# A change to a kernel

A Trainium2 kernel in Tile. Each change is traced through the code before it is run; then its result is given, and at the end why.

## The inputs

From the reference program:

~~~python
D_MODEL = 1024
BATCH = 1
SEQ = 1024
DEPTH = 1
DEC_BATCH = 8
DEC_SEQ = 8
PAST_LEN = 8192
PAGE_SIZE = 128
MIX_WIDTH = D_MODEL // 2
HEAD_SIZE = 64
N_HEADS = MIX_WIDTH // HEAD_SIZE
D_DECAY_LORA = 64
D_AAA_LORA = 64
D_MV_LORA = 32
D_GATE_LORA = 128
POOL_WIDTH = D_MODEL // 2
POOL_WINDOWS = (2, 4, 8, 16)
N_POOL_GROUPS = len(POOL_WINDOWS)
POOL_GROUP = POOL_WIDTH // N_POOL_GROUPS
POOL_BUF = max(POOL_WINDOWS) - 1
D_FF = 4 * D_MODEL
N_BRANCHES = 2
RWKV_COLS = 3 * MIX_WIDTH + D_DECAY_LORA + D_AAA_LORA + D_GATE_LORA
IN_COLS = RWKV_COLS + POOL_WIDTH + N_BRANCHES * D_MODEL
RWKV_SPLITS = (MIX_WIDTH, 2 * MIX_WIDTH, 3 * MIX_WIDTH,
               3 * MIX_WIDTH + D_DECAY_LORA, 3 * MIX_WIDTH + D_DECAY_LORA + D_AAA_LORA)
NORM_EPS = 1e-6
GN_EPS = 64e-5
kernel_name = "rwkv7_pool_gated_hybrid_step"
V_NAMES = ("v0", "v1", "v2")
~~~

The reference program's inputs, by name, type and shape:

~~~text
x_prompt: float32 [1, 1024, 1024]
x_sample: float32 [8, 8, 1024]
state_shift: float32 [1, 8, 1792]
state_pool: float32 [1, 8, 15, 512]
state_wkv: float32 [1, 8, 8, 64, 64]
c_prompt: float32 [1, 1024]
c_sample: float32 [8, 1024]
w_ada_mix: float32 [1, 1024, 3072]
b_ada_mix: float32 [1, 3072]
norm_mix: float32 [1, 1024]
w_in: float32 [1, 1024, 4352]
mu_shift: float32 [1, 1792]
w0: float32 [1, 512]
w2: float32 [1, 64, 512]
a0: float32 [1, 512]
a2: float32 [1, 64, 512]
g2: float32 [1, 128, 512]
v0: float32 [0, 512]
v1: float32 [0, 512, 32]
v2: float32 [0, 32, 512]
k_k: float32 [1, 512]
k_a: float32 [1, 512]
r_k: float32 [1, 8, 64]
ln_w: float32 [1, 512]
ln_b: float32 [1, 512]
pool_w: float32 [1, 4, 128, 128]
pool_scale: float32 [1, 512]
w_br_rwkv: float32 [1, 512, 1024]
w_br_pool: float32 [1, 512, 1024]
w_out: float32 [1, 1024, 1024]
w_ada_mlp: float32 [1, 1024, 3072]
b_ada_mlp: float32 [1, 3072]
norm_mlp: float32 [1, 1024]
w_ff1: float32 [1, 1024, 4096]
w_ff2: float32 [1, 4096, 1024]
norm_final: float32 [1024]
~~~

## The kernel

This version passes the check below. Parts that the changes do not touch are left out, as marked.

~~~python
import heapq
import math
from contextlib import ExitStack
import numpy as np
import concourse.bass as bass
import concourse.tile as tile
from concourse import mybir
F32 = mybir.dt.float32
F32R = mybir.dt.float32r
BF16 = mybir.dt.bfloat16
AF = mybir.ActivationFunctionType
ALU = mybir.AluOpType
AX = mybir.AxisListType
PSUM = bass.MemoryType.PSUM
DRAM = bass.MemoryType.DRAM
P = 128
# ... lines 17 to 20 left out
NT = NPR + NSEQ * TS
CH = [(0, 364), (364, 362), (726, 362)]
WINS = (2, 4, 8, 16)
HC = 0.5 * math.exp(-0.5)
NORM_EPS = 1e-6
GN_EPS = 64e-5
KK_EPS = 1e-12
PC = {}
_n = 0
for _name, _w in (("mu", 14), ("w0", 4), ("a0", 4), ("k_k", 4), ("k_a", 4), ("r_k", 4), ("ln_w", 4), ("ln_b", 4),
                  ("pool_scale", 4), ("norm_mix", 8), ("norm_mlp", 8), ("norm_final", 8), ("b_mix", 24), ("b_mlp", 24)):
    PC[_name] = _n
    _n += _w
NPAR = _n
# ... lines 35 to 41 stand in the diff
def const_table():
    t = np.zeros((P, NKC), np.float32)
    def put(name, a):
        o, w = KC[name]
        t[:, o:o + w] = a
    r = np.arange(P)[:, None]
    put("ident", np.eye(P))
    put("bones", (r // 64) == (np.arange(P)[None] // 64))
    i = r % 64
    j = np.arange(64)[None]
    put("strict", i < j)
    put("incl", i <= j)
    put("strict8", (i < j) & (i // 8 == j // 8))
    put("incl8", (i <= j) & (i // 8 == j // 8))
    put("qm", (i // 8) == np.arange(8)[None])
    put("icnt", 1.0 / (np.arange(16)[None] + 1.0))
    t[:, KC["one0"][0]] = 1.0
    put("par", (r % 2) == np.arange(2)[None])
    j = np.arange(32)[None]
    put("m16", (r % 32 < 16) & (j >= 16))
# ... lines 62 to 67 stand in the diff
    OVER = {"vector": 80, "scalar": 95}
    def __init__(self, pace):
        self.pace, self.on = pace, False
        self.busy = {"vector": [], "scalar": [], "gpsimd": [], "sync": []}
        self.seen, self.slots, self.table = {}, {}, 0
        self.ledger = Ledger()
        self.line = None
    def row(self, tc):
        for line in self.line.values():
            for a, b in zip(line, line[1:]):
                tc.add_manual_dep(b, a.name, mybir.DependencyInfo(mybir.DependencyClass.NoSync, mybir.DependencyReason.DATA), reason="order")
        self.line = None
    def region(self, ap):
        w = ap.ap[0][0] or 1
        p0, lo = ap.offset // w, ap.offset % w
        return p0, p0 + ap.ap[0][1], lo, lo + sum(st * (n - 1) for st, n in ap.ap[1:]) + 1
    def touch(self, ap, reads):
        p0, p1, lo, hi = self.region(ap)
        t = self.slots.get(ap.tensor.name, (0.0,))[0]
        for (a, b, c, d), x in self.seen.get(ap.tensor.name, {}).items():
            if a < p1 and p0 < b and c < hi and lo < d:
# ... lines 89 to 118 left out
    def op(self, eng, name, a, kw):
        aps = [x for x in list(a) + list(kw.values()) if hasattr(x, "tensor")]
        out, ins = aps[0], aps[1:]
        n = math.prod(out.shape[1:])
        if "dma" in name:
            t = max([self.pace.t, self.touch(out, False)] + [self.touch(x, True) for x in ins])
            t += 2000 + out.shape[0] * n * 4 / 220 if out.shape[0] <= P else 4000
        else:
            m = max([n] + [math.prod(x.shape[1:]) for x in ins])
# ... lines 128 to 134 left out
            elif name == "reciprocal":
# ... lines 136 to 149 left out
class Ledger:
# ... lines 151 to 155 left out
    def begin(self):
        self.base = {k: len(names) for k, (_, names) in self.ring.items()}
    def tile(self, name, key, bufs):
        self.home[name] = key
        self.ring.setdefault(key, (bufs, []))[1].append(name)
    def cost(self, eng, op, out, ins, a):
        n = math.prod(out.shape[1:])
        m = max([n] + [math.prod(x.shape[1:]) for x in ins])
        full = [x for x in ins if math.prod(x.shape[1:]) > 1]
# ... lines 165 to 171 left out
        if op == "reciprocal":
            return 100 + 6.3 * n
        if op == "transpose":
            return 711 * n / 512 if out.shape[0] == 64 or bass.MemoryType.PSUM in str(ins[0].space) else 1080
# ... lines 176 to 181 left out
        if len(out.shape) == 2 and ins and len(ins[0].shape) == 4 and n < 460 and ins[0].shape[2] == ins[0].shape[3]:
# ... lines 183 to 186 left out
    def product(self, shape, n, dtype):
        if dtype == F32R:
            return n / 2.4 + 14
        if shape == (32, 32):
            return 22
        if max(shape) <= 64:
# ... lines 193 to 198 stand in the diff
    def region(self, ap):
        w = ap.ap[0][0] or 1
        p0, lo = ap.offset // w, ap.offset % w
        return w, p0, p0 + ap.ap[0][1], lo, lo + sum(st * (n - 1) for st, n in ap.ap[1:]) + 1
    def add(self, eng, ins, ns, out, reads, extra=0):
        i, before = len(self.ops), set()
# ... lines 205 to 217 left out
        self.ops.append((eng, ins, ns, before, [x for x in names if x in self.home], extra))
    def schedule(self):
# ... lines 220 to 222 left out
        left, after, follow = [0] * n, [[] for _ in range(n)], [[] for _ in range(n)]
        for i, (eng, _, _, before, _, _) in enumerate(ops):
# ... lines 225 to 229 left out
        for key, (bufs, names) in self.ring.items():
# ... lines 231 to 235 left out
            place.update((x, base + k - bufs) for k, x in enumerate(new))
            for x, y in zip(new, new[1:]):
# ... lines 238 to 268 left out
        for _ in range(n):
            while True:
                best = None
                if stands and left[stands[-1]] == -1:
                    i = stands[-1]
                    t, _ = clear(i)
# ... lines 275 to 287 left out
            _, _, ns, _, names, extra = ops[i]
# ... lines 289 to 357 left out
    def tile(self, *a, **kw):
        t = self.pool.tile(*a, **kw)
        if kw.get("tag"):
            self.c.ledger.tile(t.tensor.name, (id(self), kw["tag"]), kw["bufs"])
        if self.c.on and kw.get("tag") and kw["tag"] not in self.free:
            self.c.new(kw["tag"], kw["bufs"], t)
        return t
class Need:
    def __init__(self, k, aps, banks, wait, spare, slack):
        self.k, self.aps, self.banks, self.wait, self.spare, self.slack = k, aps, banks, wait, spare, slack
# ... lines 368 to 371 left out
class Room:
    wait = 0
# ... lines 374 to 379 left out
class Either:
# ... lines 381 to 389 left out
    def wait(self):
        return min([getattr(x[1], "wait", 0) for x in self.live if self.ok(x[1])] or [0])
    def __call__(self):
        return any(self.ok(x[1]) for x in self.live)
class Pace:
# ... lines 395 to 397 left out
    def run(self, back, fore=(), until=lambda: False):
# ... lines 399 to 401 left out
        while (live or busy) and not until():
            for i in sorted(live):
                r = live[i]
                if r() if callable(r) else r <= self.t:
                    since.setdefault(i, self.t)
                    if busy and not idle and not self.split() and self.t - since[i] < getattr(r, "wait", 0):
# ... lines 408 to 430 left out
class Job:
    def __init__(self, halves, begin=None, chunks=None, tags=("mm", "mm", "mm"), after=None, xs=None):
        self.halves, self.begin, self.chunks, self.tags, self.after, self.xs = halves, begin, chunks or CH, tags, after, xs
        self.hold, self.late = None, False
class Unit:
    def __init__(self, w, go, after=None):
        self.w, self.go, self.after = w, go, after
class K:
    def __init__(self, tc, io):
# ... lines 440 to 445 left out
        self.mode = None
# ... lines 447 to 450 left out
    def nm(self, s):
        self.n += 1
        return f"{s}_{self.n}"
    def par(self, name, b=0):
        c = PC[name] + b
        return self.part[:, c:c + 1]
    def kc(self, name):
        o, w = KC[name]
        return self.kct[:, o:o + w]
    def mm(self, out, lhsT, rhs, share=1.0, **kw):
        n, mode = math.prod(rhs.shape[1:]), tuple(32 if v <= 32 else 64 if v <= 64 else 128 for v in (lhsT.shape[0], math.prod(lhsT.shape[1:])))
        was = self.mode
        if mode != was:
            self.pace.t += 150 if self.clocks.on else 200
        self.mode = mode
        if self.clocks.on:
            self.pace.t = max(self.pace.t, self.clocks.ready(lhsT, rhs), self.clocks.touch(out, False) if kw.get("start") else 0.0)
        self.pace.t += n / 2.4 + 14 if rhs.dtype == F32R else self.took(n, mode) * share
        self.product(out, lhsT, rhs)
        r = self.nc.tensor.matmul(out, lhsT, rhs, **kw)
        if self.clocks.on:
            ledger = self.clocks.ledger
            ledger.add("tensor", r.ins, ledger.product(mode, n, rhs.dtype), out, [lhsT, rhs], 92 if mode != was else 0)
        return r
    def took(self, n, mode):
        if not self.clocks.on:
# ... lines 477 to 482 stand in the diff
    def product(self, out, *ins):
        if self.clocks.on:
            for x in ins:
                self.clocks.note(x, self.pace.t, True)
# ... lines 487 to 489 left out
    def need(self, *aps, banks=("w",), wait=1000, spare=300, slack=0):
        return Need(self, aps, banks, wait, spare, slack)
    def tr(self, out, in_, ident):
        if self.mode != (P, P):
            self.pace.t += 150 if self.clocks.on else 200
        self.mode = (P, P)
        if self.clocks.on:
            self.pace.t = max(self.pace.t, self.clocks.ready(in_), self.clocks.touch(out, False))
        ns = 2 * math.prod(ident.shape[1:]) / 2.4 + 3
# ... lines 499 to 510 left out
        hi = wp.tile([P, 512], F32R, tag="whi" + x, bufs=WB[1], name=self.nm("whi"))
        lo = wp.tile([P, 512], F32R, tag="wlo" + x, bufs=WB[1], name=self.nm("wlo"))
# ... lines 513 to 519 left out
        hi, lo = t[:, 0:512], t[:, 512:1024]
        nc.scalar.activation(hi, raw, AF.Copy)
        nc.vector.tensor_tensor(lo, raw, hi.bitcast(F32), op=ALU.subtract)
        return [(hi[:, q * 128:(q + 1) * 128], lo[:, q * 128:(q + 1) * 128]) for q in range(4)]
    def mm3(self, ps, w, xh, xl, first, last, **kw):
        self.mm(ps, w[0], xh, start=first, stop=False, **kw)
        self.mm(ps, w[0], xl, start=False, stop=False, **kw)
        self.mm(ps, w[1], xh, start=False, stop=last, **kw)
    def ps(self, tag):
        return self.pp.tile([P, 512], F32, tag=tag, bufs=self.pb[tag], name=self.nm(tag))
    def stream(self, jobs, order=None):
        flat = order or [(j, h) for j in jobs for h in range(len(j.halves) if isinstance(j, Job) else 1)]
        heavy = [k for k, (j, h, *qs) in enumerate(flat) if isinstance(j, Unit) or isinstance(j, Job) and (not qs or qs[0] == 0)]
        W = {}
        def load():
            if heavy:
                j, h = flat[heavy.pop(0)][:2]
                w = j.w if isinstance(j, Unit) else j.halves[h]
                W[id(j), h] = w() if callable(w) else self.weights(w)
        for _ in range(4 if self.deep else 2):
            load()
        return self.products(flat, W, load)
    def products(self, flat, W, load):
        for j, h, *qs in flat:
# ... lines 544 to 552 left out
            if h == 0 and (not qs or qs[0] == 0):
                if not j.hold:
                    j.consume = j.begin()
                j.pss = [self.ps(t) for _, t in zip(j.chunks, j.tags)]
# ... lines 557 to 591 left out
    def row(self, pool, tag, bufs, dt=F32, w=NT):
        return pool.tile([P, w], dt, tag=tag, bufs=bufs, name=self.nm(tag))
    def wt(self, over=None, dt=F32):
        t = self.row(self.p1, "wt", 5, dt)
        if over is not None and self.clocks.on:
            self.clocks.slots[t.tensor.name] = (self.clocks.last(over.tensor.name),)
        return t
# ... lines 599 to 605 left out
        nc.scalar.activation(th, c, AF.Tanh, scale=0.5)
        nc.vector.scalar_tensor_tensor(th, th, 1.0, c, op0=ALU.add, op1=ALU.mult)
        nc.vector.tensor_scalar(th, th, 0.5, None, op0=ALU.mult)
    def ada_part(self, name, g, tile_of, sb, dst, bias, blocks, gap, turn=2000, lead=0):
        nc = self.nc
        ps = self.ps("wc")
        for k2 in range(4):
# ... lines 613 to 618 left out
            for i in range(2):
                for h in range(2):
                    q = 64 * i + 32 * h
                    self.mm(ps[q:q + 32, :], self.sT[:, 2 * k2 + i, :], ws[i][:, h * 512:(h + 1) * 512], start=k2 == 0, stop=k2 == 3, tile_position=(0, q))
# ... lines 623 to 629 left out
        for i in range(4):
            self.mm(po[:, i * 18:(i + 1) * 18], sb[:, i * 128:(i + 1) * 128], self.kc("sel"), start=True, stop=True)
        b0, step = blocks[0], blocks[1] - blocks[0]
        pick = lambda t: t.rearrange("p (g h b) q -> p g h b q", h=2, b=4)[:, b0 // 8] if step == 4 else t.rearrange("p (h b) q -> p h b q", b=8)[:, 0:2, b0:b0 + 4]
        bb = pick(self.part[:, PC[bias]:PC[bias] + 24].unsqueeze(2))
# ... lines 635 to 641 left out
    def stats(self, po, t, blocks, first, last):
        for i, b in enumerate(blocks):
            m = len(blocks) if first and i == 0 else 1
            self.mm(po[:, i:i + m], t[:, b:b + 128], self.kc("one0")[:, :m], start=first and i == 0, stop=last and i == len(blocks) - 1)
    def rms(self, po, col, blocks, out, pool, gap=2000, tag="wc"):
        nc = self.nc
        k = len(blocks)
        r = self.cp.tile([P, 16], F32, tag="rt", bufs=2, name=self.nm("rt"))[:, :k]
        nc.scalar.activation(r, po[:, col:col + k], AF.Sqrt, bias=self.eps[:, 0:1], scale=1.0 / D)
        nc.vector.reciprocal(r, r)
        R = self.row(pool, "R", 1, w=(2 if pool is self.p2 else 9) * 128).rearrange("p (b j) -> p b j", j=128)
        nc.vector.tensor_copy(R[:, :k, :], r.unsqueeze(2).to_broadcast([P, k, 128]))
        yield gap
        for i in range(0, k, 4):
            m = min(4, k - i)
            ps = self.ps(tag)
            for j in range(m):
                self.tr(ps[:, j * 128:(j + 1) * 128], R[:, i + j, :], self.kc("ident"))
# ... lines 660 to 668 left out
    def spread(self, acc, tmp, out):
        nc, n = self.nc, acc.shape[1]
        hi, lo = (tmp[:, i * HALF:i * HALF + n] for i in range(2))
        self.halves(acc, hi, lo)
        yield 5000
        for c in range(0, n, HALF // 2):
            m = min(HALF // 2, n - c)
            ps = self.ps("wc")
            for i, x in enumerate((hi, lo)):
                self.mm(ps[:, :m], self.ones, x[:, c:c + m], start=i == 0, stop=i == 1)
            self.rinv(ps, m, out[:, c:c + m], 1.0 / D, 0)
    def rinv(self, ps, n, out, scale, eps):
        nc = self.nc
        nc.scalar.activation(out, ps[:, :n], AF.Sqrt, bias=self.eps[:, eps:eps + 1], scale=scale)
        for a in range(0, n, 182):
            nc.vector.reciprocal(out[:, a:min(a + 182, n)], out[:, a:min(a + 182, n)])
    def inv(self, ps, n, out, scale, eps):
        nc = self.nc
# ... lines 687 to 692 stand in the diff
    def sums(self, hi, lo):
        ps = self.ps("w")[:, :hi.shape[1]]
        for i, x in enumerate((hi, lo)):
            self.mm(ps, self.bones, x, start=i == 0, stop=i == 1)
        return ps
    def modulate(self, h, xn, g, am, kb, c0=0, n=NT, o=0):
        nc = self.nc
        m = min(n, NPR - c0)
        nc.scalar.activation(h[:, c0 - o:c0 - o + m], xn[:, c0 - o:c0 - o + m], AF.Identity, bias=am[:, kb, 0:1], scale=g[:, kb, 0:1])
# ... lines 702 to 706 left out
    def start(self, st, order):
        nc, io = self.nc, self.io
        self.am = self.cp.tile([P, 24, 9], F32, name="am")
        g = self.cp.tile([P, 8, 9], F32, name="g1")
# ... lines 711 to 715 left out
        pr, sa, N4 = slice(0, NPR), slice(NPR, NT), NT // 4
        warm = st.tile([P, 1], F32, name="warm")
        nc.scalar.activation(warm, self.eps[:, 0:1], AF.Sqrt)
        po = self.ps("w")
        xs = []
        for kb in range(8):
            x = self.row(st, "x", 8)
            nc.sync.dma_start(x, io["xT"][kb])
            xs.append(x)
            sq = self.row(st, "sq", 3)
            nc.scalar.activation(sq, x, AF.Square)
            nc.gpsimd.tensor_copy(smp[:, kb], x[:, sa])
            for i in range(4):
                self.mm(po[32 * i:32 * i + 32, :N4], even[:, :32], sq[:, i * N4:(i + 1) * N4], start=kb == 0, stop=kb == 7, tile_position=(0, 32 * i))
# ... lines 730 to 740 left out
        rb = self.row(st, "rb", 1)
        nc.scalar.activation(r, po[:, :N4], AF.Sqrt, bias=self.eps[:, 0:1], scale=32.0 / D)
        nc.vector.reciprocal(r, r)
        for i in range(4):
            ps = self.ps("mm")
            self.mm(ps[:, :N4], even[32 * i:32 * i + 32, :], r[32 * i:32 * i + 32, :], start=True, stop=True, tile_position=(32 * i, 0))
            c = slice(i * N4, (i + 1) * N4)
# ... lines 748 to 755 left out
        for i in range(2):
            ks = slice(4 * i, 4 * i + 4)
            nc.gpsimd.tensor_tensor(smp[:, ks], smp[:, ks], rb[:, sa].unsqueeze(1).to_broadcast([P, 4, 64]), op=ALU.mult)
        def scale(i):
            self.mod_scale(g, self.am, "norm_mix", 4 * i, 4 * i + 4)
        def sample(a, b):
            ks = slice(a, b)
# ... lines 763 to 766 left out
        def rows(kb):
            x, h, hi, lo = xs[kb], self.row(st, "h", 2)[:, pr], self.hh[kb], self.hl[kb]
# ... lines 769 to 779 left out
        for _ in go:
# ... lines 781 to 813 left out
        S = {}
# ... lines 815 to 847 left out
        S = {}
# ... lines 849 to 851 left out
        return Job(self.w_in(b), begin, after=lambda: nc.sync.dma_start(dst, S["th"][:, :NT]), xs=self.hx_rows)
    def pool_cols(self, g):
        nc = self.nc
        S = {}
# ... lines 856 to 868 left out
        def after():
# ... lines 870 to 876 left out
            A, B = self.row(self.pxp, "d", 1, w=PXW), S["B"]
# ... lines 878 to 888 left out
            nc.vector.tensor_tensor(zf[:, :f], s[:, 15:15 + f], self.kc("icnt")[:, :f], op=ALU.mult)
# ... lines 890 to 901 left out
    def pools(self):
        nc = self.nc
        self.pl = {}
        for g in range(4):
# ... lines 906 to 909 left out
            for c0, n in CH:
                m = min(n, NPR - c0)
                yield self.need(z[:, c0:c0 + m], plw, zs, wait=0, spare=6000)
# ... lines 913 to 916 left out
                sc = self.par("pool_scale", g)
                nc.scalar.activation(hi[:, c0:c0 + n], ps[:, :n], AF.Copy, scale=sc)
# ... lines 919 to 922 left out
    def front(self, f):
        nc, io = self.nc, self.io
        fs = slice(f * 128, (f + 1) * 128)
# ... lines 926 to 928 left out
        yield X(12)
        wa = self.wt()
        nc.sync.dma_start(wa, self.d_x[12])
        yield X(4 + f)
        k, kk = self.wt(), self.wt()
# ... lines 934 to 946 stand in the diff
            self.mm(ps[:, :n], w2a2[0:64, :], wa[0:64, c0:c0 + n], start=True, stop=True)
            nc.scalar.activation(t1[:, c0:c0 + n], ps[:, :n], AF.Tanh, bias=self.hp[:, f:f + 1], scale=0.5)
# ... lines 949 to 954 stand in the diff
        e = self.row(self.p1, "e", 1, w=1112)
        ev = e[:, :1040].rearrange("p (c j) -> p c j", j=65)
        es = e[:, 1040:1112].rearrange("p (c j) -> p c j", j=9)
        nc.gpsimd.memset(ev[:, :, 0], 1.0)
        nc.gpsimd.memset(es[:, :, 0], 1.0)
        end = self.sm.tile([P, 24], F32, tag="end", bufs=2, name=self.nm("end"))
        bk = self.p1.tile([P, NC, 2, 64], F32, tag="bk", bufs=1, name=self.nm("bk"))
        if f:
            yield lambda: ("c", f - 1, 0) in self.done
        for c0, n in FH:
            s, cs = slice(c0, c0 + n), slice(c0 // 64, (c0 + n) // 64)
            t, a, x = t1[:, s], tha[:, s], k[:, s]
            yield self.room()
            nc.vector.tensor_scalar(t, t, 1.0, None, op0=ALU.add)
            nc.vector.tensor_tensor_scan(t, self.kscan[:, :n], t, 0.0, ALU.mult, ALU.add)
            m = min(n, NPR - c0)
            nc.scalar.activation(ev[:, c0 // 64:(c0 + m) // 64, 1:65], cut(t1[:, c0:c0 + m]), AF.Exp, scale=-HC)
            if m < n:
# ... lines 973 to 979 stand in the diff
            nc.vector.tensor_tensor(cut(x), cut(x), g, op=ALU.mult)
            nc.vector.scalar_tensor_tensor(a, a, 1.0, kk[:, s], op0=ALU.add, op1=ALU.mult)
            for h, hs in enumerate(HB):
                yield self.room()
                nc.vector.tensor_tensor(bk[hs, cs, h, :], cut(x[hs]), cut(t[hs]), op=ALU.mult)
                nc.vector.scalar_tensor_tensor(bk[hs, cs, 1 - h, :], cut(a[hs]), 0.5, cut(t[hs]), op0=ALU.mult, op1=ALU.mult)
            if c0 == 0:
                yield self.room()
                self.cur = dict(bk=bk, end=end, kk=kk, r=r, ev=ev, es=es, z=self.z, qs={})
# ... lines 989 to 993 left out
        nc.vector.scalar_tensor_tensor(k, r, self.par("r_k", f), k, op0=ALU.mult, op1=ALU.mult)
        q = [self.wt(x, F32R) for x in (t1, tha)]
        self.halves(k, *q)
        v = self.wt(k)
        nc.sync.dma_start(v, self.d_x[8 + f])
        self.cur.update(q=q, v=v)
    def ra(self, d, u):
        nc, kk, r, ev, es = self.nc, d["kk"], d["r"], d["ev"], d["es"]
        C = 8 if u < 2 else 1
        cs = slice(8 * u, 8 * u + C)
        ra = self.p1.tile([P, C, 2, 64], F32, tag=f"ra{C}", bufs=2 if u < 2 else 1, name=self.nm("ra"))
        d["qs"][u] = dict(ra=ra)
        if u < 2:
            nc.vector.scalar_tensor_tensor(ra[:, :, 1, :], cut(kk[:, :NPR])[:, cs], -1.0, ev[:, cs, 0:64], op0=ALU.mult, op1=ALU.mult)
            nc.vector.tensor_tensor(ra[:, :, 0, :], cut(r[:, :NPR])[:, cs], ev[:, cs, 1:65], op=ALU.mult)
        else:
            nc.vector.scalar_tensor_tensor(cut8(ra[:, 0, 1, :]), cut8(kk[:, NPR:NT]), -1.0, es[:, :, 0:8], op0=ALU.mult, op1=ALU.mult)
# ... lines 1011 to 1017 left out
    def bonus(self, f, d):
        nc, (hi, lo), v, bv = self.nc, d["q"], d["v"], self.wt(d["kk"])
        for c0, n in CH:
            s = slice(c0, c0 + n)
            yield self.need(hi[:, s], lo[:, s], wait=0)
            nc.vector.tensor_tensor(bv[:, s], self.sums(hi[:, s], lo[:, s]), v[:, s], op=ALU.mult)
        nc.sync.dma_start(self.d_bv[f], bv)
    def unit(self, f, d, u):
        nc = self.nc
        bk, end, v, ad, ao = (d[k] for k in ("bk", "end", "v", "ad", "ao"))
        ident = self.kc("ident")
        prompt = u < 2
        c0, C = 8 * u, 8 if prompt else 1
        cs = slice(c0, c0 + C)
# ... lines 1032 to 1035 left out
        tl = lambda tag, shape, n=2: self.p1.tile([P, C] + shape, F32, tag=f"{tag}{C}", bufs=n if prompt else 1, name=self.nm(tag))
# ... lines 1037 to 1039 left out
        if prompt:
            at = Q["at"] = tl("at", [2, 64])
            ak = at[:, :, 1, :]
            rest = [uv[hs, :, 1 - h, :] for h, hs in enumerate(HB)]
            for h, hs in enumerate(HB):
                self.swap(rest[h], cut(self.d_x[8 + f][hs, c0 * 64:(c0 + C) * 64]))
            strict, incl = self.kc("strict"), self.kc("incl")
        else:
            strict, incl = self.kc("strict8"), self.kc("incl8")
            ak = Q["ak"] = tl("ak", [64])
        for a in range(0, C, 4):
            m = min(4, C - a)
            us = slice(a, a + m)
            cu = slice(c0 + a, c0 + a + m)
            yield self.need(bk[:, cu], ra[:, us], banks=("w", "w"))
            pss = [self.ps("w") for _ in HB]
# ... lines 1056 to 1083 left out
        ps = self.ps("w")
# ... lines 1085 to 1096 left out
        for a in range(0, C, 4):
            m = min(4, C - a)
            yield self.need(bh[:, a:a + m], wait=0, spare=900, slack=600)
# ... lines 1100 to 1122 left out
        nc.vector.tensor_tensor(cut32(n16), ad[:, :16, :], self.kc("m16").unsqueeze(1).to_broadcast([P, 16, 32]), op=ALU.mult)
# ... lines 1124 to 1126 left out
        at, prod, tt = layer(self.hv()), self.hv(), self.tt
# ... lines 1128 to 1149 left out
    def level(self, d):
# ... lines 1151 to 1153 left out
        at = lambda ps, g, c: ps[g, c * 32:(c + 1) * 32]
        tp = lambda g: dict(start=True, stop=True, tile_position=(g.start, g.start))
        yield self.need(n16, xd)
        ps = self.ps("w")
# ... lines 1158 to 1161 left out
        nc.vector.tensor_tensor(nd, cut32(ps), self.kc("i32").unsqueeze(1).to_broadcast([P, 16, 32]), op=ALU.add)
        yield self.need(nd, zd)
        ps = self.ps("w")
# ... lines 1165 to 1174 left out
        ps = self.ps("w")
        for c in range(16):
            for os in HB:
                lo = slice(os.start, os.start + 32)
                self.mm(ps[os.start + 32:os.start + 64, c * 32:(c + 1) * 32], ao[lo, c, :], x32[lo, c, :], start=True, stop=True,
                        tile_position=(os.start, os.start + 32))
# ... lines 1181 to 1185 left out
        ps = self.ps("w")
        for c in range(16):
            for os in HB:
                hi = slice(os.start + 32, os.start + 64)
                self.mm(ps[os.start:os.start + 32, c * 32:(c + 1) * 32], pt[hi, c, :], z[hi, c, 32:64], start=True, stop=True,
                        tile_position=(os.start + 32, os.start))
# ... lines 1192 to 1194 left out
    def affine(self, f, d):
        nc, z = self.nc, d["z"]
        def first(u, share=1.0):
            Q = d["qs"][u]
            uv, at = Q["uv"], Q["at"]
            pss = [self.ps("w") for _ in range(2)]
# ... lines 1201 to 1211 left out
        def second(u, tag="w", share=1.0):
            Q = d["qs"][u]
            ab, ra, w = Q["ab"], Q["ra"], Q["at"][:, :, 0, :]
            pss = [self.ps(tag) for _ in range(2)]
            for i in range(8):
                for h, hs in enumerate(HB):
                    os = HB[1 - h]
                    self.mm(pss[i // 4][hs, i % 4 * 128:(i % 4 + 1) * 128], w[os, i, :], ab[os, i, h, :], share=share, start=True, stop=True,
                            tile_position=(os.start, hs.start))
# ... lines 1221 to 1232 left out
        yield self.need(z, A[0], banks=("w", "w"))
# ... lines 1234 to 1244 left out
        yield self.need(A[1], B[1], banks=("w", "w"))
        beside(second(1))
        self.done.add(("s", f, 1))
    def chain(self, f, d):
        nc = self.nc
        end = d["end"]
        S = None
        for u in range(2):
# ... lines 1253 to 1261 left out
            for i in range(8):
                c = 8 * u + i
                at = slice(i * 64, (i + 1) * 64)
                S1 = self.sm.tile([P, 64], F32, tag="S", bufs=3, name=self.nm("S"))
                if S is None:
                    nc.vector.tensor_copy(S1, pn[:, at])
                else:
                    for hs in HB:
                        self.mm(pn[hs, at], ra[hs, i, 1, :], S[hs, :], start=False, stop=True, skip_group_check=True)
                    for hs, os in zip(HB, HB[::-1]):
                        self.mm(py[os, at], S[hs, :], ra[hs, i, 0, :], share=0.2, start=False, stop=True, skip_group_check=True,
                                tile_position=(hs.start, os.start))
                    nc.vector.scalar_tensor_tensor(S1, S, end[:, c:c + 1], pn[:, at], op0=ALU.mult, op1=ALU.add)
                S = S1
                if i < 7:
                    yield self.need(S, banks=(), wait=LS[f], spare=700)
# ... lines 1278 to 1289 left out
    def sample(self, f, d):
# ... lines 1291 to 1297 left out
        qm = self.kc("qm")
        um = iv()
        x, x2 = (sm.tile([P, 64], F32, tag="xs", bufs=2, name=self.nm("x")) for _ in range(2))
        yield self.need(ak, uv, s0, ra, banks=("w", "w"))
        px, ps = self.ps("w"), self.ps("w")
        for h, hs in enumerate(HB):
            os = HB[1 - h]
            self.mm(px[os, 0:64], ak[hs, 0, :], uv[hs, 0, h, :], start=True, stop=True, tile_position=(hs.start, os.start))
        for h, hs in enumerate(HB):
            os = HB[1 - h]
            self.mm(ps[os, :], ra[hs, 0, 1, :], s0[hs, :], start=True, stop=True, tile_position=(hs.start, os.start))
        nc.scalar.activation(x2, px[:, 0:64], AF.Copy)
        nc.vector.tensor_tensor(qv(um), qv(ps), qm.unsqueeze(2).to_broadcast([P, 8, 64]), op=ALU.mult)
        nc.vector.tensor_reduce(x, um.rearrange("p (q v) -> p v q", v=64), axis=AX.X, op=ALU.add)
        nc.gpsimd.tensor_tensor(x, x, x2, op=ALU.add)
        yield self.need(x, z)
# ... lines 1314 to 1316 left out
        for h, os in enumerate((HB[1], HB[0])):
            nc.scalar.activation(uv[os, 0, h, :], px[os, 0:64], AF.Copy)
        yield self.need(uv, ab, s0)
        py = self.ps("w")
        for h, hs in enumerate(HB):
# ... lines 1322 to 1332 left out
        for h in range(2):
            um = iv()
            nc.vector.tensor_tensor(qv(um), uv[:, 0, h, :].unsqueeze(1).to_broadcast([P, 8, 64]),
                                    qm.unsqueeze(2).to_broadcast([P, 8, 64]), op=ALU.mult)
            ums.append(um)
        yield self.need(*ums)
        pn = self.ps("w")
        for h, hs in enumerate(HB):
# ... lines 1341 to 1344 left out
    def post(self, f):
        nc = self.nc
        fs = slice(f * 128, (f + 1) * 128)
# ... lines 1348 to 1350 left out
        else:
            y = self.wt()
            nc.sync.dma_start(y, self.d_y[f])
        def gate(*over):
            g2 = self.sm.tile([P, P], F32, tag="sw", bufs=2, name=self.nm("sw"))
            nc.sync.dma_start(g2, self.io["g2"][:, fs])
            sg, bv = (self.wt(x) for x in over)
            nc.sync.dma_start(sg, self.d_x[13])
            nc.sync.dma_start(bv, self.d_bv[f])
            for c0, n in CH:
                yield self.need(g2, sg[:, c0:c0 + n], wait=0)
# ... lines 1362 to 1365 left out
        if last:
            bv, sg = yield from gate(*self.held[:2])
            sq = self.wt(self.held[2])
        else:
            sq = self.wt()
        def piece(c0, n):
            s = slice(c0, c0 + n)
            yield self.need(y[:, s], wait=0)
            ps = self.ps("w")
            self.mm(ps[:, :n], self.kc("bones"), y[:, s], start=True, stop=True)
# ... lines 1376 to 1390 stand in the diff
            for i in range(2):
                self.orr[i][3] = self.row(self.hx, "hx", 16, F32R)
            hi, lo = self.orr[0][3], self.orr[1][3]
            for c0, n in CH:
                s = slice(c0, c0 + n)
                nc.scalar.activation(hi[:, s], y[:, s], AF.Copy)
                nc.vector.tensor_tensor(lo[:, s], y[:, s], hi[:, s].bitcast(F32), op=ALU.subtract)
        else:
            hi, lo = (self.row(self.p1, "wt", 5, F32R) for _ in range(2))
            for c0, n in CH:
                self.halves(y[:, c0:c0 + n], hi[:, c0:c0 + n], lo[:, c0:c0 + n])
            for c0, n in CH:
                s = slice(c0, c0 + n)
# ... lines 1404 to 1419 stand in the diff
            nc.vector.tensor_tensor(y, y, bv, op=ALU.add)
            nc.vector.tensor_tensor(y, y, sg, op=ALU.mult)
            hi, lo = (self.row(self.p1, "wt", 5, F32R) for _ in range(2))
            self.halves(y, hi, lo)
            self.held = sg, y, hi
# ... lines 1425 to 1427 left out
    def heads(self):
        for f in range(4):
# ... lines 1430 to 1435 left out
            if f == 3:
                self.y3 = self.wt()
# ... lines 1438 to 1448 left out
    def ada_fill(self):
        wt = lambda: self.wt()[:, :1024]
        asb = self.wt()[:, :512]
        yield from self.ada_part("w_ada_mix", 2, wt, asb, self.am, "b_mix", (16, 20), 5000)
# ... lines 1453 to 1470 left out
    def run(self):
        tc, nc, io = self.tc, self.nc, self.io
        with ExitStack() as ctx:
            self.cp = ctx.enter_context(tc.tile_pool(name="cp", bufs=1))
# ... lines 1475 to 1481 left out
            self.d_t = [scratch(f"d_t{i}_", 8) for i in range(7)]
            self.pp, self.pb = Pool(self.clocks, ctx.enter_context(tc.tile_pool(name="pp", bufs=2, space=PSUM))), {"mm": 4, "w": 2, "wc": 2}
            self.part = self.cp.tile([P, NPAR], F32, name="part")
            nc.gpsimd.dma_start(self.part, io["par"])
# ... lines 1486 to 1493 stand in the diff
                nc.vector.tensor_scalar(self.hp[:, 4 * i:4 * i + 4], self.part[:, PC[nme]:PC[nme] + 4], 0.5, None, op0=ALU.mult)
            nc.vector.tensor_scalar(self.hp[:, 12:16], self.hp[:, 8:12], -1.0, 1.0, op0=ALU.mult, op1=ALU.add)
            self.mu1 = self.cp.tile([P, 14], F32, name="mu1")
            nc.vector.tensor_scalar(self.mu1, self.part[:, PC["mu"]:PC["mu"] + 14], -1.0, 1.0, op0=ALU.mult, op1=ALU.add)
            self.sst = self.cp.tile([P, 14, 8], F32, name="sst")
            nc.gpsimd.dma_start(self.sst, io["sst"])
            self.ns = self.cp.tile([P, 14, 9], F32, name="ns")
            self.aq = self.cp.tile([P, 24, 9], F32, name="aq")
            self.ada_load()
            self.hh, self.hl = [], []
            for _ in range(8):
                self.hh.append(self.row(self.hx, "hx", 16, F32R))
                self.hl.append(self.row(self.hx, "hx", 16, F32R))
# ... lines 1507 to 1512 left out
    def iv(self):
        return self.p1.tile([P, 32, 32], F32, tag="iv", bufs=2, name=self.nm("iv"))
    def hv(self):
        return self.p1.tile([P, 512], F32, tag="hv", bufs=3, name=self.nm("hv"))
    def phase1(self, ctx):
# ... lines 1518 to 1521 left out
        def sigm(t):
            nc.scalar.activation(t, t, AF.Tanh, scale=0.5)
# ... lines 1524 to 1536 left out
        with ExitStack() as cs:
            st = cs.enter_context(tc.tile_pool(name="st", bufs=1))
            back = self.start(st, order)
        self.sm = Pool(self.clocks, ctx.enter_context(tc.tile_pool(name="sm", bufs=1)))
        self.p1 = Pool(self.clocks, ctx.enter_context(tc.tile_pool(name="p1", bufs=1)))
# ... lines 1542 to 1546 left out
        self.bones = sm.tile([P, P], F32R, name="bones")
        nc.gpsimd.tensor_copy(self.bones, self.kc("bones"))
# ... lines 1549 to 1555 left out
        self.orr = [[None] * 4 for _ in range(2)]
        self.clocks.on = True
        self.clocks.ledger.begin()
        self.pace.split = lambda: self.mode != (P, P)
        self.pace.run(back, [self.chains(), self.heads(), self.pools(), self.or_rows()])
        self.clocks.on = False
# ... lines 1562 to 1585 left out
        S = {}
# ... lines 1587 to 1596 left out
    def pair(self, src, hi, lo, eng=None):
        self.nc.scalar.activation(hi, src, AF.Copy)
        (eng or self.nc.vector).tensor_tensor(lo, src, hi.bitcast(F32), op=ALU.subtract)
        return [(hi[:, q * 128:(q + 1) * 128], lo[:, q * 128:(q + 1) * 128]) for q in range(4)]
    def phase2(self):
# ... lines 1602 to 1739 left out
        def go(xs, banks, start, stop):
            def run(w):
                pss = banks()
# ... lines 1743 to 1749 left out
        def ff1_pair(j, early=False, rest=False):
            S, A, b11 = {}, {}, self.d_t[B11][j // 2][:, H2[j % 2]]
            s1 = self.d_x[8 + j // 2][:, H2[j % 2]] if early or rest else None
            put = lambda o, src: nc.sync.dma_start(self.d_t[o][j // 2][:, H2[j % 2]], src)
# ... lines 1754 to 1784 left out
            def banks(k):
# ... lines 1786 to 1796 left out
            def sq(t):
# ... lines 1798 to 1902 left out
        def ask(i, g, m, new):
# ... lines 1904 to 1906 left out
            need = {5: ((0, 1), (1, 1)), 3: ((0, 0), (1, 0)), 1: ((0, 0),), 6: ((0, 0),), 7: ((0, 0), (0, 1)), 4: ((1, 1),), 2: ((1, 0),)}[i]
# ... lines 1908 to 1948 left out
        def ff2_unit(n, g, m):
            i = stages[n][0]
            chain = i in (3, 6, 7, 4)
            def banks():
                if g == 0 and not chain:
                    ACC[m] = [self.ps(("mm", "mm", "w", "wc")[m]) for _ in cs]
# ... lines 1955 to 1975 left out
        def last_units():
            out = []
            for ci, (c0, n) in enumerate(FCH[1:]):
                for m in range(4):
                    for g in range(4):
# ... lines 1981 to 1992 left out
                        def wt(ci=ci, m=m, g=g):
                            if m < 2:
                                return ff2_w(2, g, m)()
                            if ci == 0:
                                keep[m, g] = ff2_w(2, g, m, HX)()
                            return keep[m, g]
                        out.append((Unit(wt, run, after), 0))
            return out
        def norm3():
            for gi, (c0, n) in enumerate(FCH):
# ... lines 2003 to 2007 left out
                acc, rb = w0[:, :n], w0[:, HALF:HALF + n]
                order = (4, 5, 6, 7, 0, 1, 2, 3)
                for k, m in enumerate(order):
# ... lines 2011 to 2030 left out
                for m in (3, 7, 0, 1, 2, 4, 5, 6):
                    x = self.xr[m][:, c0:c0 + n]
                    nc.vector.scalar_tensor_tensor(x, x, self.par("norm_final", m), rb, op0=ALU.mult, op1=ALU.mult)
# ... lines 2034 to 2036 left out
        def wait(k):
# ... lines 2038 to 2046 left out
        U = lambda j: [(j, h) for h in range(len(j.halves))]
# ... lines 2048 to 2055 left out
        order += [(wait(("h2", 0)), 0)]
        for j in range(0, NE, 2):
            order += [(u, 0) for us in zip(ff1_pair(j, early=True), ff1_pair(j + 1, early=True)) for u in us]
        order += [(wait(("h2", 1)), 0)]
# ... lines 2060 to 2071 left out
    def residual(self, x, gt):
        nc = self.nc
        def consume(c0, n, ps):
            m = min(n, NPR - c0)
            nc.vector.scalar_tensor_tensor(x[:, c0:c0 + m], ps[:, :m], gt[:, 0:1], x[:, c0:c0 + m], op0=ALU.mult, op1=ALU.add)
            if m < n:
                t = self.p2.tile([P, 64], F32, tag="rs", bufs=2, name=self.nm("rs"))
                nc.vector.tensor_tensor(t.rearrange("p (q t) -> p q t", t=8), ps[:, m:n].rearrange("p (q t) -> p q t", t=8),
                                        gt[:, 1:9].unsqueeze(2).to_broadcast([P, 8, 8]), op=ALU.mult)
# ... lines 2081 to 2086 stand in the diff
        return x[0][:, c0:c0 + n] if c0 < HALF else x[1][:, c0 - HALF:c0 - HALF + n]
    return x[:, c0:c0 + n]
def cut(t):
    return t.rearrange("p (c j) -> p c j", j=64)
def cut32(t):
# ... lines 2092 to 2094 left out
HB = (slice(0, 64), slice(64, 128))
PXW = 1097
NC = 17
FH = [(0, 512), (512, 576)]
FP = [(0, 512), (512, 288), (800, 288)]
# ... lines 2100 to 2102 left out
FCH = [(HALF, HALF), (0, 288), (288, 256)]
_OUTS = [("o_y", (8, P, NT)), ("o_ns", (P, 14, 9)), ("o_np", (P, 4, 9, 15)), ("o_wp", (4, P, 64)), ("o_ws", (4, P, 512))]
def _pack(a):
    c = np.ascontiguousarray
    f = lambda w, m: c(w.reshape(-1, P, m, P).transpose(2, 1, 0, 3).reshape(m, P, -1))
    am = a["w_ada_mix"][0].reshape(8, P, 3 * D)
    x = np.concatenate([a["x_prompt"].reshape(NPR, D), a["x_sample"].reshape(NSEQ * TS, D)])
    cc = np.concatenate([a["c_prompt"], a["c_sample"]])
    rows = [a["mu_shift"], a["w0"], a["a0"], a["k_k"], a["k_a"], a["r_k"], a["ln_w"], a["ln_b"], a["pool_scale"],
            a["norm_mix"], a["norm_mlp"], a["norm_final"], a["b_ada_mix"], a["b_ada_mlp"]]
    par = np.concatenate([r.reshape(-1, P) for r in rows])
    br = np.concatenate([a["w_br_rwkv"][0], a["w_br_pool"][0]])
    ff2 = a["w_ff2"][0].reshape(8, 4, P, 4, 2, P).transpose(0, 3, 2, 4, 1, 5).reshape(8, 4, P, 1024)
    return {
        "xT": c(x.T.reshape(8, P, NT)),
        "cT": c(cc.T.reshape(8, P, 9).transpose(1, 0, 2)),
        "par": c(par.T),
        "kc": const_table(),
        "w_ada_mix": c(np.concatenate([am[..., 0:512], am[..., 1024:1536], am[..., 512:1024], am[..., 1536:2048], am[..., 2048:]],
# ... lines 2122 to 2128 left out
        "w2a2": c(np.concatenate([a["w2"][0], a["a2"][0]])),
# ... lines 2130 to 2135 left out
def _unpack(o):
    c = np.ascontiguousarray
# ... lines 2138 to 2144 left out
def build(arrays):
# ... lines 2146 to 2148 left out
    for name, a in arrays.items():
        io[name] = nc.dram_tensor(f"in_{name}", a.shape, mybir.dt.from_np(a.dtype), kind="ExternalInput").ap()
    for name, shape in _OUTS:
        io[name] = nc.dram_tensor(name, shape, F32, kind="ExternalOutput").ap()
# ... lines 2153 to 2155 left out
def kernel(**inputs):
    from concourse.bass_utils import run_bass_kernel_spmd as _run
    arrays = _pack({k: np.asarray(v) for k, v in inputs.items()})
    nc = build(arrays)
    r = _run(nc, [{f"in_{k}": v for k, v in arrays.items()}], core_ids=[0])
    return _unpack({n: np.asarray(r.results[0][n]) for n, _ in _OUTS})
~~~

## The check

Each version is built for the chip and then run in the instruction-level simulator with its race detector on. The run must end, and the outputs must be finite and agree with the reference within bounds. A version can fail by a data race, a semaphore race, a deadlock, NaN or inf, wrong values, a read of memory that it has not written, or a refusal by the build. The simulator fills memory that was never written with NaN and refuses most reads of bytes that still belong to an earlier tile. Tile gives a tile its slot at its first write; tiles of one tag take their slots in the order in which the code first writes them, while other ready work may be reordered; a deadlock over slots is found when the kernel is built.

## Change 1, to the kernel above

~~~diff
--- before.py
+++ after.py
@@ -35,7 +35,7 @@
 KC = {}
 _n = 0
 for _name, _w in (("ident", 128), ("bones", 128), ("strict", 64), ("incl", 64), ("strict8", 64), ("incl8", 64),
-                  ("qm", 8), ("icnt", 16), ("one0", 9), ("par", 2), ("m16", 32), ("i32", 32), ("sel", 18)):
+                  ("qm", 8), ("icnt", 16), ("one0", 9), ("par", 2), ("m16", 32), ("i32", 32), ("sel", 18), ("fan", 128)):
     KC[_name] = (_n, _w)
     _n += _w
 NKC = _n
@@ -62,6 +62,7 @@
     put("i32", (r % 32) == j)
     j = np.arange(18)[None]
     put("sel", (r // 32 % 2 == j // 9) & (r % 32 == j % 9))
+    put("fan", (r % 32 < 16) == (np.arange(P)[None] < 64))
     return t
 class Clocks:
     TABLE = {AF.Sqrt: 1, AF.Exp: 2, AF.Tanh: 2}
@@ -193,6 +194,8 @@
             return max(58, 0.78 * n + 11)
         if shape == (128, 32):
             return 0.47 * n
+        if shape == (32, 128):
+            return max(58, 0.68 * n)
         if shape == (128, 128):
             return max(207, 1.62 * n + 60)
         return max(58, 1.05 * n)
@@ -477,6 +480,8 @@
             return max(n / 0.6 * min(mode) / 128, 30) + 3
         if mode == (64, 128):
             return n + 10
+        if 32 in mode and P in mode:
+            return max(40, 0.6 * n)
         if mode == (64, 64):
             return 170 if n < 16 else 2 * n if n > 256 else 40 + n / 2
         return 20 if mode == (32, 32) else n / 0.6 + 5 if min(mode) > 32 else n / 1.2
@@ -687,6 +692,18 @@
         nc.scalar.activation(out, ps[:, :n], AF.Identity, bias=self.eps[:, eps:eps + 1], scale=scale)
         for a in range(0, n, 182):
             nc.vector.reciprocal(out[:, a:min(a + 182, n)], out[:, a:min(a + 182, n)])
+    def strips(self, x, scale, eps):
+        nc, n = self.nc, x.shape[1] // 4
+        ps = self.ps("w")
+        for i in range(4):
+            self.mm(ps[32 * i:32 * i + 32, :n], self.kc("bones")[:, 48:80], x[:, i * n:(i + 1) * n], start=True, stop=True, tile_position=(0, 32 * i))
+        r = x[:, :n]
+        nc.scalar.activation(r, ps[:, :n], AF.Sqrt, bias=self.eps[:, eps:eps + 1], scale=256.0 * scale)
+        nc.vector.reciprocal(r, r)
+        return r
+    def wide(self, ps, r, i, o=0):
+        q = slice(32 * i, 32 * i + 32)
+        self.mm(ps[:, o:o + r.shape[1]], self.kc("fan")[q], r[q], start=True, stop=True, tile_position=(32 * i, 0))
     def halves(self, src, hi, lo):
         self.nc.scalar.activation(hi, src, AF.Copy)
         self.nc.vector.tensor_tensor(lo, src, hi.bitcast(F32), op=ALU.subtract)
@@ -934,13 +951,9 @@
         nc.sync.dma_start(k, self.d_x[4 + f])
         for c0, n in FH:
             nc.scalar.activation(kk[:, c0:c0 + n], k[:, c0:c0 + n], AF.Square, scale=self.par("k_k", f))
-        hi, lo = (self.row(self.p1, "wt", 5, F32R) for _ in range(2))
-        for c0, n in FH:
-            self.halves(kk[:, c0:c0 + n], hi[:, c0:c0 + n], lo[:, c0:c0 + n])
-        for c0, n in FP:
-            yield self.need(hi[:, c0:c0 + n], lo[:, c0:c0 + n], wait=0)
-            self.rinv(self.sums(hi[:, c0:c0 + n], lo[:, c0:c0 + n]), n, kk[:, c0:c0 + n], 1.0, 1)
-        t1, tha = self.wt(hi), self.wt(lo)
+        yield self.need(kk, wait=0)
+        n2 = self.strips(kk, 1.0, 3)
+        t1, tha = self.wt(), self.wt()
         for c0, n in FP:
             yield self.need(wa, w2a2, banks=("w", "w"))
             ps = self.ps("w")
@@ -949,6 +962,14 @@
             ps = self.ps("w")
             self.mm(ps[:, :n], w2a2[64:128, :], wa[64:128, c0:c0 + n], start=True, stop=True)
             nc.scalar.activation(tha[:, c0:c0 + n], ps[:, :n], AF.Tanh, bias=self.hp[:, 4 + f:5 + f], scale=0.5)
+        for i in (3, 1):
+            yield self.need(n2, banks=("w", "w"), wait=0)
+            pss = [self.ps("w")[:, :HALF // 2] for _ in range(2)]
+            for j, ps in zip((i, i - 1), pss):
+                self.wide(ps, n2, j)
+            for j, ps in zip((i, i - 1), pss):
+                s = slice(j * HALF // 2, (j + 1) * HALF // 2)
+                nc.vector.scalar_tensor_tensor(kk[:, s], k[:, s], self.par("k_k", f), ps, op0=ALU.mult, op1=ALU.mult)
         yield X(f)
         r = self.wt(wa)
         nc.sync.dma_start(r, self.d_x[f])
@@ -973,7 +994,6 @@
                 nc.scalar.activation(es[:, :, 1:9], cut8(t1[:, NPR:NT]), AF.Exp, scale=-HC)
             nc.scalar.activation(t, t, AF.Exp, scale=HC)
             yield self.room()
-            nc.vector.scalar_tensor_tensor(kk[:, s], x, self.par("k_k", f), kk[:, s], op0=ALU.mult, op1=ALU.mult)
             g = bk[:, cs, 0, :]
             nc.vector.tensor_scalar(g, cut(a), self.hp[:, 8 + f:9 + f], self.hp[:, 12 + f:13 + f], op0=ALU.mult, op1=ALU.add)
             yield self.room()
@@ -1376,15 +1396,21 @@
             nc.vector.scalar_tensor_tensor(y[:, s], ps[:, :n], -1.0 / 64, y[:, s], op0=ALU.mult, op1=ALU.add)
             nc.scalar.activation(sq[:, s], y[:, s], AF.Square)
             yield self.need(sq[:, s], wait=0)
-            ps = self.ps("w")
-            self.mm(ps[:, :n], self.kc("bones"), sq[:, s], start=True, stop=True)
-            self.rinv(ps, n, sq[:, s], 1.0 / 64, 2)
-            nc.vector.tensor_tensor(y[:, s], y[:, s], sq[:, s], op=ALU.mult)
+            r = self.strips(sq[:, s], 1.0 / 64, 4)
+            m = n // 4
+            for i in (0, 2):
+                yield self.need(r, banks=("w", "w"), wait=0)
+                pss = [self.ps("w")[:, :m] for _ in range(2)]
+                for j, ps in zip((i, i + 1), pss):
+                    self.wide(ps, r, j)
+                for j, ps in zip((i, i + 1), pss):
+                    t = y[:, c0 + j * m:c0 + j * m + m]
+                    nc.vector.tensor_tensor(t, t, ps, op=ALU.mult)
             nc.scalar.activation(y[:, s], y[:, s], AF.Identity, bias=self.par("ln_b", f), scale=self.par("ln_w", f))
             nc.vector.tensor_tensor(y[:, s], y[:, s], bv[:, s], op=ALU.add)
             nc.vector.tensor_tensor(y[:, s], y[:, s], sg[:, s], op=ALU.mult)
         if last:
-            for i, (c0, n) in enumerate(CH):
+            for i, (c0, n) in enumerate(LCH):
                 yield lambda: ("c", 3, min(i, 1)) in self.done
                 yield from piece(c0, n)
             yield lambda: "op" in self.done
@@ -1404,16 +1430,15 @@
                 yield self.need(hi[:, s], lo[:, s], wait=0)
                 nc.vector.scalar_tensor_tensor(y[:, s], self.sums(hi[:, s], lo[:, s]), -1.0 / 64, y[:, s], op0=ALU.mult, op1=ALU.add)
                 nc.scalar.activation(sq[:, s], y[:, s], AF.Square)
-                self.halves(sq[:, s], hi[:, s], lo[:, s])
-            yield self.need(hi, lo, wait=0)
-            for c0, n in CH:
-                s = slice(c0, c0 + n)
-                yield self.need(hi[:, s], lo[:, s], wait=0)
-                self.inv(self.sums(hi[:, s], lo[:, s]), n, sq[:, s], 1.0 / 64, 2)
-            nc.scalar.activation(sq, sq, AF.Sqrt)
-            for c0, n in CH:
-                s = slice(c0, c0 + n)
-                nc.vector.tensor_tensor(y[:, s], y[:, s], sq[:, s], op=ALU.mult)
+            yield self.need(sq, wait=0)
+            r = self.strips(sq, 1.0 / 64, 4)
+            for i in (0, 2):
+                yield self.need(r, banks=("w", "w"), wait=0)
+                for j in (i, i + 1):
+                    ps, s = self.ps("w")[:, :HALF // 2], slice(j * HALF // 2, (j + 1) * HALF // 2)
+                    self.wide(ps, r, j)
+                    nc.vector.tensor_tensor(y[:, s], y[:, s], ps, op=ALU.mult)
+                s = slice(i * HALF // 2, (i + 2) * HALF // 2)
                 nc.scalar.activation(y[:, s], y[:, s], AF.Identity, bias=self.par("ln_b", f), scale=self.par("ln_w", f))
             yield self.need(y[:, 0:1], banks=(), wait=0)
             bv, sg = yield from gate(sq, hi)
@@ -1486,8 +1511,8 @@
             self.clocks.line = {"vector": [], "scalar": []}
             self.kct = self.cp.tile([P, NKC], F32, name="kct")
             nc.gpsimd.dma_start(self.kct, io["kc"])
-            self.eps = self.cp.tile([P, 3], F32, name="eps")
-            for i, v in enumerate((NORM_EPS, KK_EPS, GN_EPS)):
+            self.eps = self.cp.tile([P, 5], F32, name="eps")
+            for i, v in enumerate((NORM_EPS, KK_EPS, GN_EPS, 256 * KK_EPS, 256 * GN_EPS)):
                 nc.gpsimd.memset(self.eps[:, i:i + 1], v)
             self.hp = self.cp.tile([P, 16], F32, name="hp")
             for i, nme in enumerate(("w0", "a0", "k_a")):
@@ -2081,6 +2106,7 @@
                 nc.gpsimd.tensor_tensor(x[:, NPR:NT], x[:, NPR:NT], t, op=ALU.add)
         return consume
 HALF = NT // 2
+LCH = [(0, 364), (364, 364), (728, 360)]
 Q2 = [(0, HALF // 2), (HALF // 2, HALF // 2)]
 def col(x, c0, n):
     if isinstance(x, (tuple, list)):
~~~

### Trace

1. The hunks in order.
- `KC` gains `fan` (128 columns); `const_table` fills it with `(r % 32 < 16) == (col < 64)`.
- `Ledger.product` and `took`: cost numbers for 32×128 modes; they alter pacing and emission order only.
- New `strips`: four column-tile matmuls into one `"w"` bank, Sqrt and reciprocal into `x[:, :n]`. New `wide`: one row-tile matmul, 32 rows by 128 columns.
- `front`: the `hi`/`lo` tiles (tag `wt`) go; `strips(kk, 1.0, 3)`; a `wide` loop with two `"w"` banks rewrites `kk`; the later `kk` product is removed.
- `piece`: `strips` and `wide` replace `rinv`; `LCH` replaces `CH`.
- The non-last branch of `post`: the same, over the whole row.
- `eps` grows to 5 columns; `LCH` is defined.

2. Sizes. `NT` = 1024 + 64 = 1088, `HALF` = 544, `HALF // 2` = 272 = 1088 // 4, so the strip width and the `wide` slices agree. 272 fp32 fits a 512-column bank. `LCH` covers 0–364, 364–728, 728–1088; the quarters are 91, 91 and 90, all exact, where 362 would not divide by 4. `start` already issues fp32 matmuls with `tile_position=(0, 32 * i)` into `po[32 * i:32 * i + 32, :N4]` and with `(32 * i, 0)`. Here the positions equal the start partitions: the output at 32i in `strips`, and `fan[q]`, `r[q]` at 32i in `wide`. The Trainium skill, "TensorE: Matmul & The Clock Gate", requires exactly this match. An odd width of 91 fp32 starts at a multiple of 4 bytes, and the operands come from `self.wt()` with `dt=F32`, not F32R.

3. Does `strips` give the head sums? `bones[:, 48:80]`: columns 48–63 are 1 for rows 0–63, columns 64–79 for rows 64–127. So `ps[32i + m, t]` is the head-0 sum of column `i*n + t` for m < 16 and the head-1 sum for m ≥ 16. All 128 partitions × n columns are written before `ps[:, :n]` is read. Each matmul has `start=True, stop=True` on its own quadrant; nothing accumulates, so the written-bits do not matter.

4. Is the factor 256 right? `r = 1/sqrt(256*scale*S + 256*eps) = (1/16)/sqrt(scale*S + eps)`. In `wide`, `fan[32i + k, m]` is 1 for k < 16 with m < 64 and for k ≥ 16 with m ≥ 64, so each output adds 16 equal values and the 1/16 cancels. Column 3 of `eps` is `256 * KK_EPS`, used by `front` where column 1 was; column 4 is `256 * GN_EPS`, used by `post` where column 2 was. All five are memset. The old non-last form, sqrt of a reciprocal, is the same quantity. The Sqrt argument is at least 2.56e-10, so the reciprocal is finite.

5. Does `r = x[:, :n]` spoil an input? The Sqrt overwrites the first quarter of `x`, which matmul i = 0 read; it also reads the `ps` that this matmul wrote, and Tile tracks the write after read. Quarters 1–3 are not needed again except as destinations.

6. The `front` loop, with `n2 = kk[:, 0:272]`. Trip i = 3: `wide` j = 3 and j = 2 read `n2[96:128]` and `n2[64:96]`; the vector ops write `kk[:, 816:1088]` and `kk[:, 544:816]`, outside `n2`. Trip i = 1: `wide` j = 1 and j = 0 are both issued first; then `kk[:, 272:544]` is written, and last `kk[:, 0:272]`, which is `n2`. Every read of `n2` precedes that write in program order. The result is `k * k_k * rinv`, as in the removed line. That line used `x = k[:, s]` before `tensor_tensor(cut(x), cut(x), g, ...)` changed it; the new product comes earlier still, on unchanged `k`. One tensor input is in PSUM, which the vector engine allows; both SBUF operands start at partition 0.

7. Can two row tiles hit one bank? The Trainium skill, "PSUM — Partial Sum Buffer", warns that different row tiles writing one bank at once collide. In `front` and `piece` the two `wide` calls of a trip write two live tiles, `pss[0]` and `pss[1]`, so two banks. With `"w": 2`, a bank is reused only after release, that is after the vector read, which waits for the matmul. In the non-last branch j = 0 and j = 1 take the two banks; j = 2 waits for the release of the j = 0 tile. The `strips` bank is written by column tiles on disjoint quadrants, which that page permits.

8. Slots of `"w"`. Between `self.ps("w")` and the last reader there is no `yield` in `strips` or in any new trip, so no other generator emits in between. In trip order, `pss[0]` needs the release of the tile two back, whose readers are earlier in program order. In `front`, the `strips` tile is released by its Sqrt; the Tanh pairs follow, then the `wide` pairs. No release depends on a later instruction. Whether another generator holds a `"w"` tile across a `yield` lies in lines left out; `need(..., banks=("w", "w"))` is the form already guarding two-bank use in `unit` and `sample`.

9. Slots of `wt` (5 bufs). Old order in `front`: wa, k, kk, hi, lo, t1, tha, r; new: wa, k, kk, t1, tha, r. Two allocations are gone and the peak stays five: wa, k, kk, t1, tha. `r = self.wt(wa)` needs a released slot; wa's last reader is the final `w2a2` matmul, earlier in program order. Previously t1 and tha took the slots of hi and lo; now they take the slots that hi and lo took. The `over` argument only sets `clocks.slots`, an estimate. Then `q` replaces t1 and tha, and `v` replaces k, unchanged. The slot count holds.

10. `post`, non-last. `y` is scaled by quarters j = 0..3; after i = 0 the `ln_w` step covers 0–544, after i = 2 it covers 544–1088, each after its two products. `sq` is written whole over `CH` before `strips`. `gate(sq, hi)` takes two `wt` tiles: hi and lo are now released earlier, sq after the last `wide`.

11. `post`, last. Piece 0: t = 0–91, 91–182, 182–273, 273–364, matching `x[:, i*n:(i+1)*n]` of `sq[:, 0:364]`. Piece 2: 728 + 90j up to 1088. Do the new bounds outrun the gates? Piece 0 ends at 364 < 512 and waits for `("c", 3, 0)`; pieces 1 and 2 wait for `("c", 3, 1)` as before. The later `CH` loop for hi and lo runs after all pieces. Columns 726–728 simply move to piece 1.

12. Space. `kct` grows by 512 bytes per partition, `eps` by 8 bytes. The SBUF total cannot be formed from the printed lines. The replay in `Ledger.schedule` and the `Clocks.op` costs are also left out; the new instructions are of kinds those already handle.

13. Weighing. No printed line shows a fault. The riskiest new access is the write of `kk[:, 0:272]` over `n2`, closed by `for i in (3, 1)` with both `self.wide(ps, n2, j)` calls ahead of the vector loop. Residual risks, in order: a slot deadlock from the changed emission order, then SBUF space for 512 more bytes, then a bank check on row tiles. The forecast is a pass.

Verdict before the run: it passes the check (chance of passing: 80 in 100).

### Result

The version passed the check. It also gave the right result on a Trainium2 chip.

## Why change 1 passed

A near version failed with a data race:

~~~text
PsumBankConflict: PSUM bank conflict (core 0): PE WRITE(w_1057_7985) and the earlier PE WRITE(w_1057_7985) both use PSUM bank 0, partitions 0-31, and nothing orders them: the earlier instruction is PE instruction #4852 and engine PE is only synchronized with PE instructions through #4830. PSUM collision: two Tensor Engine matmuls from different row tiles (stationary operands at SBUF partitions 0 and 32, tiling mode 32x128) write the same PSUM bank quadrant (partitions 0-127 and 0-127) without ordering. The PE array runs different row tiles of one tiling mode concurrently; on trn2 this is NRT error 1004 (PSUM_COLLISION) at 4 or more fp32 columns per matmul and silently wrong sums at 1-2 colum [cut]
~~~

From that version to this one:

~~~diff
--- before.py
+++ after.py
@@ -1398,9 +1398,13 @@
             yield self.need(sq[:, s], wait=0)
             r = self.strips(sq[:, s], 1.0 / 64, 4)
-            yield self.need(r, wait=0)
-            ps = self.ps("w")
-            for i in range(4):
-                self.wide(ps, r, i, i * n // 4)
-            nc.vector.tensor_tensor(y[:, s], y[:, s], ps[:, :n], op=ALU.mult)
+            m = n // 4
+            for i in (0, 2):
+                yield self.need(r, banks=("w", "w"), wait=0)
+                pss = [self.ps("w")[:, :m] for _ in range(2)]
+                for j, ps in zip((i, i + 1), pss):
+                    self.wide(ps, r, j)
+                for j, ps in zip((i, i + 1), pss):
+                    t = y[:, c0 + j * m:c0 + j * m + m]
+                    nc.vector.tensor_tensor(t, t, ps, op=ALU.mult)
             nc.scalar.activation(y[:, s], y[:, s], AF.Identity, bias=self.par("ln_b", f), scale=self.par("ln_w", f))
             nc.vector.tensor_tensor(y[:, s], y[:, s], bv[:, s], op=ALU.add)
~~~

The riskiest place is `wide`. Each call is a row tile, `tile_position=(32 * i, 0)`, and writes all 128 partitions of its output. The deciding rule is in the Trainium skill, "PSUM — Partial Sum Buffer": different row tiles must not write one bank at the same time, and software has to keep them apart. The message applies the same rule.

The near version took one `ps = self.ps("w")` in `piece` and ran `self.wide(ps, r, i, i * n // 4)` for all four i into it. The message names one tile, `w_1057_7985`, for both writes, with stationary operands at partitions 0 and 32 in mode 32x128. That pair is i = 0 and i = 1 of this loop: `fan[q]` starts at partitions 0 and 32 there, and this loop is the only code that differs between the two versions. Their columns are disjoint, 0–90 and 91–181 at n = 364, but the bank is shared. At 90 or 91 columns per matmul the message puts this at error 1004 on trn2 (not run).

The passing version takes `pss = [self.ps("w")[:, :m] for _ in range(2)]`, one live tile per row tile, so two banks. In trip i = 2 each tile gets a slot only after the `tensor_tensor` that read the earlier tile, and that read follows its matmul. `start` is protected the same way, by `ps = self.ps("mm")` inside its row-tile loop.

The trace in hindsight. Step 7 decided it: it cited the row-tile rule and found that the two `wide` calls of a trip write `pss[0]` and `pss[1]`, the lines that differ from the near version. Step 8 (a `"w"` tile held across a `yield` elsewhere) and step 12 (the SBUF total, `Ledger.schedule`) rested on left-out lines and said so. Step 2 took `NPR`, `NSEQ` and `TS` from the reference sizes; `CH` ending at 1088 confirms the sum. The result settles all three doubts of step 13: no slot deadlock, room for the 512 extra bytes of `kct`, and no bank conflict.

To carry over. When a change issues matmuls of one tiling mode with different row positions in `tile_position` onto the same output partitions, check that each one writes its own live PSUM tile or is ordered after the others. Disjoint columns of one bank do not keep row tiles apart.
